# Two-layer transformer with differential, latent and sliding-window attention branches

A Trainium2 kernel in Tile, and a series of changes to it. Each change is traced through the code, then its result is given.

The fp32 operands of the projections, scores and value products are split into a high part and a low part in F32R, and products are summed in PSUM from the terms that matter. Per layer, `sw`, `da` and `mla` project queries, keys and values with `unit`, compute scores into `sc` banks (the second chunk in `two_rows` goes to an `mm` bank), take maxima on VectorE and exponentials on ScalarE, and multiply by the values through transposed weights. Results, gates and row factors go to DRAM, and `merge` reads them back for the branch projections, after which `tail` applies `w_out`. Projection generators queued in `fillers` are advanced between attention steps so that TensorE has work. Tile places the semaphores and gives out the slots of each tag: eight PSUM banks shared by `mm`, `av`, `sc` and `tr`, and SBUF pools that open and close with each branch.

## The inputs

The reference program's inputs, by name, type and shape:

~~~text
x: float32 [1, 1024, 1024]
p: float32 [2, 1, 1024, 256]
positions: int32 [1, 1024]
rel_bias: float32 [32, 12]
norm_pre: float32 [2, 1024]
norm_post: float32 [2, 1024]
w_in: float32 [2, 1024, 7328]
da_lambda: float32 [2, 4, 64]
da_subln: float32 [2, 128]
mla_q_norm: float32 [2, 256]
mla_w_qb: float32 [2, 256, 768]
mla_kv_norm: float32 [2, 128]
mla_w_kvb: float32 [2, 128, 1024]
sw_sinks: float32 [2, 8]
w_br_a: float32 [2, 512, 1024]
w_br_b: float32 [2, 512, 1024]
w_br_c: float32 [2, 512, 1024]
w_out: float32 [2, 1024, 1024]
w_ple_gate: float32 [2, 1024, 1024]
w_ple_proj: float32 [2, 256, 1024]
~~~

## The kernel

This version passes the check below. Parts that the changes do not touch are left out, as marked.

~~~python
import math
from contextlib import ExitStack
import numpy as np
import concourse.bacc as _bacc
import concourse.bass as bass
import concourse.tile as tile
from concourse import mybir
from concourse.bass_utils import run_bass_kernel_spmd
F32 = mybir.dt.float32
F32R = mybir.dt.float32r
I32 = mybir.dt.int32
AF = mybir.ActivationFunctionType
ALU = mybir.AluOpType
AX = mybir.AxisListType
P = 128
S = 1024
D = 1024
DEPTH = 2
KT = D // P
PLE = 256
NEG = -1e30
EPS = 1e-6
FILL = (3, 2, 2, 1, 1, 5, 3)
BANKS = dict(mm=3, av=1, sc=2, tr=2)
OFF = dict(aq=0, ak=512, av=1024, az=1536, bq=2048, bkv=2304, bkr=2432, bz=2464,
           cq=2976, ck=3488, cv=3616, cz=3744, g=4256)
ROPE_INV = (
    1.0, 0.5623413324356079, 0.3162277638912201, 0.17782793939113617,
# ... lines 29 to 31 left out
TWO_PI = (6.283203125, -1.7762184143066406e-05, -5.5631971918046474e-08, -4.298538521657624e-12)
POW20_MOD = (0.3369140625, -8.803496893960983e-05)
PI_BELOW = 3.1415925
MLA_SCALE = 96.0 ** -0.5
def t5_bucket(n):
    if n < 16:
        return n
    return min(16 + int(math.log(n / 16) / math.log(8.0) * 16), 31)
def consts_main():
    c = np.zeros((P, 260), np.float32)
    c[:, 0:128] = np.eye(P, dtype=np.float32)
    q, j = np.arange(P)[:, None], np.arange(P)[None, :]
    c[:, 128:256] = np.where(j > q, np.float32(NEG), np.float32(0.0))
    for p in range(P):
        c[p, 256] = np.float32(ROPE_INV[p % 16])
    return c
class Builder:
    def __init__(self, tc, ctx, io):
        self.tc, self.nc, self.ctx, self.io = tc, tc.nc, ctx, io
        self.n = 0
    def uid(self, s):
        self.n += 1
        return f"{s}_{self.n}"
    def pool(self, name, ctx=None, **kw):
        kw.setdefault("bufs", 1)
        return (ctx or self.ctx).enter_context(self.tc.tile_pool(name=self.uid(name), **kw))
    def copy(self, eng, out, in_, scale=None):
        nc = self.nc
        if eng == "a":
# ... lines 61 to 64 left out
        else:
# ... lines 66 to 68 left out
            else:
                e.tensor_scalar(out, in_, scale, None, ALU.mult)
    def split(self, H, L, src, he="a", le="v", scale=None):
        nc = self.nc
        self.copy(he, H, src, scale)
        h = H.bitcast(F32)
        if scale is None:
            (nc.vector if le == "v" else nc.gpsimd).tensor_tensor(L, src, h, ALU.subtract)
        else:
            nc.vector.scalar_tensor_tensor(L, src, scale, h, ALU.mult, ALU.subtract)
    def keep(self, ins):
        return self.tc.keep_in_program_order(ins)
    def mm(self, ps, terms):
        n = len(terms)
        for i, (w, x) in enumerate(terms):
            self.nc.tensor.matmul(ps, w, x, start=i == 0, stop=i == n - 1)
    def setup(self):
# ... lines 86 to 92 left out
        self.ones = cp.tile([P, P], F32, name="ones")
        nc.vector.memset(self.ones, 1.0)
        self.eps = cp.tile([P, 1], F32, name="eps")
        nc.vector.memset(self.eps, EPS)
        nc.scalar.activation(pe.tile([P, 1], F32, name="root"), self.eps, AF.Sqrt)
        self.x0 = [pe.tile([P, D], F32, tag="x", bufs=8, name=self.uid("x")) for _ in range(8)]
        self.pe = pe
        cm = cp.tile([P, 260], F32, name="cm")
        pre = [cp.tile([P, 8], F32, name=f"pre{l}") for l in range(DEPTH)]
        self.pi = cp.tile([P, P], I32, name="pi")
        self.tb = pe.tile([P, 32, 12], F32, name="tb")
        self.W0 = []
        def load_x(t):
            nc.sync.dma_start(self.x0[t], io["x"][0, t * P:(t + 1) * P, :])
# ... lines 107 to 126 left out
        self.xT_d = self.dr.tile([D, S], F32, name="xT_d")
        self.o_d = {(l, b): self.dr.tile([512, S], F32, name=f"o_d{l}{b}")
                    for l in range(DEPTH) for b in "abc"}
        self.g_d = self.dr.tile([3 * D, S], F32, name="g_d")
        self.z_d = {(l, b): self.dr.tile([512, S], F32, name=f"z_d{l}{b}")
                    for l in range(DEPTH) for b in "abc"}
        self.bias_d = self.dr.tile([P, 12 * 384], F32, name="bias_d")
        self.rope_d = self.dr.tile([3, 16, S], F32, name="rope_d")
        self.r_d = {(l, b): self.dr.tile([n, S], F32, name=f"r_d{l}{b}")
                    for l in range(DEPTH) for b, n in (("a", 4), ("b", 8), ("c", 8))}
        self.vecs = [{"pre": pre[l]} for l in range(DEPTH)]
    def setup_vecs(self):
        nc, io, cp = self.nc, self.io, self.cp
        for l in range(DEPTH):
# ... lines 141 to 144 left out
            for nm, src, k in (("subln", io["da_subln"][l], 1), ("qn", io["mla_q_norm"][l], 2),
                               ("kvn", io["mla_kv_norm"][l], 1), ("post", io["norm_post"][l], 8)):
                t = cp.tile([P, k], F32, name=f"{nm}{l}")
# ... lines 148 to 150 left out
    def setup_lambda(self, tp):
        nc, io = self.nc, self.io
        for l in range(DEPTH):
            lm = tp.tile([P, 4, 64], F32, tag="lm", name=f"lm{l}")
# ... lines 155 to 157 left out
            pr = tp.tile([P, 2, 64], F32, tag="pr", name=f"pr{l}")
            lv = lm.rearrange("p (a b) d -> p a b d", b=2)
            nc.gpsimd.tensor_tensor(pr, lv[:, :, 0, :], lv[:, :, 1, :], ALU.mult)
            sm = tp.tile([P, 2], F32, tag="sm", name=f"sm{l}")
# ... lines 162 to 164 left out
            nlam = self.cp.tile([P, 1], F32, name=f"nlam{l}")
# ... lines 166 to 168 left out
            sub = self.cp.tile([P, 1], F32, name=f"sub{l}")
            nc.gpsimd.tensor_scalar(sub, self.vecs[l]["subln"], 1.0 - lam_init, None, ALU.mult)
            self.vecs[l]["sub"] = sub
    def setup_bias(self, tp):
# ... lines 173 to 176 left out
        G = tp.tile([P, 12, 384], F32, name="G")
# ... lines 178 to 186 left out
    def setup_trig(self, tp):
        nc, pi = self.nc, self.pi
        ang, v, k, d1, d0, a1 = (tp.tile([P, P], F32, name=n) for n in
                                 ("ang", "vv", "kk", "d1", "d0", "a1"))
        V = nc.vector
        def rnd(out, in_, step):
            m = 1.5 * 2.0 ** 23 * step
            V.tensor_scalar(out, in_, m, None, ALU.add)
            V.tensor_scalar(out, out, m, None, ALU.subtract)
        def fold(x, dc):
            for d, c in dc:
                V.scalar_tensor_tensor(x, d, -TWO_PI[c], x, ALU.mult, ALU.add)
# ... lines 199 to 218 left out
        tr = tp.tile([P, 3, P], F32, name="trig")
        sn = tp.tile([P, 2, P], F32, name="sincos")
# ... lines 221 to 226 left out
        self.cosT = self.cp.tile([P, 8, 2, 16], F32, name="cosT")
        self.sinT = self.cp.tile([P, 8, 2, 16], F32, name="sinT")
# ... lines 229 to 240 left out
    def load_raw(self, src, pool=None, bufs=2, tag="w"):
        kt, n = src.shape[0] // P, src.shape[1]
        raw = (pool or self.w).tile([P, kt, n], F32, tag=tag + "r", bufs=bufs, name=self.uid("wr"))
        self.nc.sync.dma_start(raw, src.rearrange("(k p) n -> p k n", p=P))
        return raw
    def load_w(self, src, arr=None, le="v", pool=None, bufs=2, tag="w"):
        pool = pool or self.w
        kt, n = src.shape[0] // P, src.shape[1]
        raw = self.W0.pop(0) if self.W0 else self.load_raw(src, pool, bufs, tag)
        if arr is not None:
            return arr(raw)
        H = pool.tile([P, kt, n], F32R, tag=tag + "H", bufs=bufs, name=self.uid("wH"))
        L = pool.tile([P, kt, n], F32R, tag=tag + "L", bufs=bufs, name=self.uid("wL"))
        with self.tc.high_priority():
            self.split(H, L, raw, he="a", le=le)
        return H, L
    def psum(self, tag):
        return self.ps.tile([P, 512], F32, tag=tag, bufs=BANKS[tag],
                            name=self.uid(tag))
    def group(self, ps, kts, stat, mov):
        terms = []
        for kt in range(kts):
            sH, sL = stat(kt)
            mH, mL = mov(kt)
            terms += [(sH, mH), (sH, mL), (sL, mH)]
        n = len(terms)
        for i, (w, x) in enumerate(terms):
            self.nc.tensor.matmul(ps, w, x, start=i == 0, stop=i == n - 1)
            if i % 6 == 5:
                yield
    def unit(self, W, kts, rhs, evac, c0=0, halves=(0, 1), m=P, tag="mm"):
        H, L = W
        for hf in halves:
            ps = self.psum(tag)
            yield from self.group(ps[:m], kts, lambda kt: (H[:, kt, c0:c0 + m], L[:, kt, c0:c0 + m]),
                                  lambda kt: rhs[hf][kt])
            with self.tc.high_priority():
                evac(hf, ps)
            yield
    def big_tiles(self):
        return [[tuple(self.big.tile([P, 512], F32R, tag="big", bufs=32, name=self.uid("big"))
                       for _ in range(2)) for kt in range(KT)] for hf in range(2)]
    def win(self, l, c, n=P):
        return self.io["w_in"][l][:, c:c + n]
    def later(self, *gens, front=False):
        gens = list(gens)
        if front:
            i = 1 if self.fillers and self.fillers[0] is self.started else 0
            self.fillers[i:i] = gens
        else:
            self.fillers += gens
        return gens
    def fill(self, n):
        while n > 0 and self.fillers:
            self.started = self.fillers[0]
            try:
                next(self.fillers[0])
                n -= 1
            except StopIteration:
                self.fillers.pop(0)
    def drain(self, *gens):
        if self.fillers and self.fillers[0] is self.started and self.started not in gens:
            gens = (self.started, *gens)
        for g in gens:
            for _ in g:
                pass
            if g in self.fillers:
                self.fillers.remove(g)
    @staticmethod
    def by_halves(*units):
        for hf in range(2):
            for u in units:
                for _ in range(5):
                    next(u)
        for u in units:
            next(u, None)
    def weave(self, gen, n):
        for _ in gen:
            self.fill(n)
    def sq_add(self, pool, st, src, eng="g"):
        nc = self.nc
        if st is None:
            acc = pool.tile([P, 512], F32, tag="acc", bufs=2, name=self.uid("acc"))
            nc.scalar.activation(acc, src, AF.Square)
            return acc
        sq = pool.tile([P, 512], F32, tag="sq", bufs=2, name=self.uid("sq"))
        nc.scalar.activation(sq, src, AF.Square)
        (nc.gpsimd if eng == "g" else nc.vector).tensor_tensor(st, st, sq, ALU.add)
        return st
    def rstd(self, pool, acc, n):
# ... lines 331 to 335 left out
        st = pool.tile([P, 4], F32, tag="rs", bufs=2, name=self.uid("rs"))
        nc.scalar.activation(st, ps[:, 0:4], AF.Sqrt, bias=self.eps, scale=1.0 / n)
        nc.vector.reciprocal(st, st)
        dg = pool.tile([P, 4, P], F32, tag="dg", bufs=1, name=self.uid("dg"))
# ... lines 340 to 345 left out
    def norm_split(self, pool, x, w, rs, H, L, he="a", le="v"):
        nc = self.nc
        m = pool.tile([P, 512], F32, tag="m", bufs=2, name=self.uid("m"))
        nc.vector.scalar_tensor_tensor(m, x, w, rs, ALU.mult, ALU.mult)
        self.split(H, L, m, he, le)
    def entry(self):
# ... lines 352 to 355 left out
        for hf in range(2):
            xs = self.x0[hf * 4:hf * 4 + 4]
            for x in xs:
                sq = pl.tile([P, D], F32, tag="xsq", bufs=1, name=self.uid("xsq"))
                st = pl.tile([P, 2], F32, tag="xst", bufs=4, name=self.uid("xst"))
# ... lines 361 to 364 left out
            for kt in range(KT):
# ... lines 366 to 369 left out
                H, L = self.hT[hf][kt]
# ... lines 371 to 373 left out
    def z_unit(self, l, b, j):
        W = self.load_w(self.win(l, OFF[b + "z"] + j * P))
        def evac(hf, ps):
            st = self.zp.tile([P, 512], F32, tag="zs", bufs=2, name=self.uid("zs"))
            self.copy("a", st, ps)
            self.nc.sync.dma_start(
                self.z_d[l, b][j * P:(j + 1) * P, hf * 512:(hf + 1) * 512], st)
        yield from self.unit(W, KT, self.hT, evac)
    def g_unit(self, l, bi, j):
        W = self.load_w(self.win(l, OFF["g"] + bi * D + j * P))
        def evac(hf, ps):
            st = self.zp.tile([P, 512], F32, tag="zs", bufs=2, name=self.uid("zs"))
            self.copy("a", st, ps)
            r0 = bi * D + j * P
            self.nc.sync.dma_start(self.g_d[r0:r0 + P, hf * 512:(hf + 1) * 512], st)
        yield from self.unit(W, KT, self.hT, evac)
    def stack_q(self, pool, l, c, tiles):
        W = self.load_w(self.win(l, c))
        def evac(hf, ps):
            sl = slice(hf * 512, hf * 512 + 512)
            for m in range(2):
                self.split(tiles[m][0:64, sl], tiles[m][64:128, sl], ps[m * 64:m * 64 + 64], scale=0.125)
        yield from self.unit(W, KT, self.hT, evac)
    def stack_k(self, pool, l, c, tiles, swapped):
        W = self.load_w(self.win(l, c))
        def evac(hf, ps):
            sl = slice(hf * 512, hf * 512 + 512)
            for m in range(2):
                self.split(tiles[m][0:64, sl], tiles[m][64:128, sl], ps[m * 64:m * 64 + 64])
                self.nc.sync.dma_start(swapped[m][0:64, sl].bitcast(F32), tiles[m][64:128, sl].bitcast(F32))
                self.nc.sync.dma_start(swapped[m][64:128, sl].bitcast(F32), tiles[m][0:64, sl].bitcast(F32))
        yield from self.unit(W, KT, self.hT, evac)
    def rows_q(self, pool, l, c, tiles):
        W = self.load_w(self.win(l, c))
        def evac(hf, ps):
            sl = slice(hf * 512, hf * 512 + 512)
            for m in range(2):
                a, b = slice(m * 64, m * 64 + 64), slice(64 - m * 64, 128 - m * 64)
                self.split(tiles[m][a, sl], tiles[m][b, sl], ps[a], scale=0.125)
        yield from self.unit(W, KT, self.hT, evac)
    def rows_k(self, pool, l, c, tiles, low):
        W = self.load_w(self.win(l, c))
        def evac(hf, ps):
            sl = slice(hf * 512, hf * 512 + 512)
            for m in range(2):
                a, b = slice(m * 64, m * 64 + 64), slice(64 - m * 64, 128 - m * 64)
                self.split(tiles[m][a, sl], low[a, sl], ps[a])
                self.nc.sync.dma_start(tiles[m][b, sl].bitcast(F32), tiles[m][a, sl].bitcast(F32))
        yield from self.unit(W, KT, self.hT, evac)
    def v_unit(self, pool, l, c, put):
        W = self.load_w(self.win(l, c))
        def evac(hf, ps):
            vT = pool.tile([P, 512], F32, tag="vT", bufs=1, name=self.uid("vT"))
            self.copy("a", vT, ps)
            tr = self.psum("tr")
            for t in range(4):
                self.nc.tensor.transpose(tr[:, t * P:(t + 1) * P], vT[:, t * P:(t + 1) * P], self.ident)
            put(hf, tr.rearrange("p (t d) -> p t d", t=4))
        yield from self.unit(W, KT, self.hT, evac)
    def put_rows(self, pool, l, b, R):
        n = R.shape[1]
        tr = self.psum("tr")
        self.nc.tensor.transpose(tr[:n, 0:P], R, self.ident)
        rt = self.zp.tile([n, P], F32, tag="rt", name=self.uid("rt"))
        self.nc.vector.tensor_copy(rt, tr[:n, 0:P])
        self.nc.sync.dma_start(self.r_d[l, b].rearrange("h (i p) -> (h i) p", p=P), rt)
    def wt_tiles(self, pool, bufs=2):
        return tuple(pool.tile([P, 512], F32R, tag=t, bufs=bufs, name=self.uid(t)) for t in ("wtH", "wtL"))
    def diag_tiles(self, pool):
        self.diag = [tuple(pool.tile([P, 512], F32R, name=self.uid("wd")) for _ in range(2))
                     for _ in range(2)]
        for t in self.diag:
            for x in t:
                self.nc.gpsimd.memset(x[:, 0:P].bitcast(F32), 0.0)
    def sw(self, l):
        nc = self.nc
        with ExitStack() as ctx:
            pl = self.pool("sw", ctx)
            sink = pl.tile([P, 8], F32, name=self.uid("sink"))
            nc.gpsimd.dma_start(sink, self.io["sw_sinks"][l:l + 1, :].to_broadcast([P, 8]))
            bias = pl.tile([P, 8, 256], F32, name=self.uid("swb"))
            nc.gpsimd.dma_start(bias, self.bias_ap(4, 8))
            pe = self.pool("swe", ctx, side="right")
            kA = [pe.tile([P, S], F32R, name=self.uid("kA")) for _ in range(2)]
            qs = [pe.tile([P, S], F32R, name=self.uid("q")) for _ in range(2)]
            kB = [pl.tile([P, S], F32R, name=self.uid("kB")) for _ in range(2)]
            qs += [pl.tile([P, S], F32R, name=self.uid("q")) for _ in range(6)]
            Vp = pl.tile([P, 2, 2, 4, P], F32R, name=self.uid("Vp"))
            self.sums = pl.tile([P, 8, 8], F32, name=self.uid("sums"))
            R = pl.tile([P, 8, 8], F32, name=self.uid("R"))
            def put(hf, tr):
                for g in range(2):
                    self.split(Vp[:, g, hf, :, 0:64], Vp[:, g, hf, :, 64:128],
                               tr[:, :, g * 64:(g + 1) * 64])
            self.by_halves(self.stack_k(pl, l, OFF["ck"], kA, kB),
                           self.stack_q(pl, l, OFF["cq"], qs[0:2]))
            self.drain(self.stack_q(pl, l, OFF["cq"] + P, qs[2:4]))
            self.drain(self.v_unit(pl, l, OFF["cv"], put))
            rest = self.later(self.stack_q(pl, l, OFF["cq"] + 2 * P, qs[4:6]),
                              self.stack_q(pl, l, OFF["cq"] + 3 * P, qs[6:8]), front=True)
            late = None
            for g in range(2):
                if g == 1:
                    self.drain(*rest)
                    if not l:
                        self.setup_vecs()
                        self.setup_lambda(pl)
                        self.setup_trig(pl)
                for i in range(8):
                    t = self.sw_tile(l, pl, g, i, bias, sink, qs, kA[g], kB[g], Vp)
                    next(t)
                    self.fill(FILL[0])
                    if late:
                        next(late, None)
                    late = t
            self.fill(FILL[0])
            next(late, None)
            nc.vector.reciprocal(R, self.sums)
            self.put_rows(pl, l, "c", R.rearrange("p h i -> p (h i)"))
            self.fill(FILL[5])
    def sw_tile(self, l, pl, g, i, bias, sink, qs, kA, kB, Vp):
        nc = self.nc
        v = self.vecs[l]
        k0 = 0 if i else P
        w = 256 - k0
        nk = w // P
        pss, mx = [], pl.tile([P, 4], F32, tag="mx", bufs=4, name=self.uid("mx"))
        for c in range(2):
            ps = self.psum("sc").rearrange("p (h k) -> p h k", h=2)
            for hh in range(2):
                q = qs[g * 4 + c * 2 + hh][:, i * P:(i + 1) * P]
                sl = slice((i - 1) * P + k0, (i + 1) * P)
                self.mm(ps[:, hh, k0:], [(q, kA[:, sl]), (q, kB[:, sl])])
            h0 = g * 4 + c * 2
            nc.vector.tensor_tensor(ps[:, :, k0:], ps[:, :, k0:], bias[:, h0:h0 + 2, k0:], ALU.add)
            nc.vector.tensor_reduce(mx[:, 2 * c:2 * c + 2], ps[:, :, k0:], AX.X, ALU.max)
            pss.append(ps)
        sk = sink[:, g * 4:g * 4 + 4]
        st = pl.tile([P, 3, 4], F32, tag="st", bufs=4, name=self.uid("st"))
        nm, sm, es = st[:, 0], st[:, 1], st[:, 2]
        nc.vector.tensor_tensor(mx, mx, sk, ALU.max)
        nc.vector.tensor_scalar(nm, mx, -1.0, None, ALU.mult)
        nc.vector.tensor_tensor(es, sk, mx, ALU.subtract)
        nc.scalar.activation(es, es, AF.Exp)
        e = pl.tile([P, 4, 256], F32, tag="e", bufs=3, name=self.uid("e"))
        for h in range(4):
            nc.scalar.activation(e[:, h, k0:], pss[h // 2][:, h % 2, k0:], AF.Exp,
                                 bias=nm[:, h:h + 1], accum_out=sm[:, h:h + 1])
        nc.vector.tensor_tensor(self.sums[:, g * 4:g * 4 + 4, i], sm, es, ALU.add)
        yield
        terms = []
        for kk in range(nk):
# ... lines 526 to 529 left out
            H, L = self.wt_tiles(pl, 3)
# ... lines 531 to 540 left out
    def fold_halves(self, pl, av, n):
        lo = self.zp.tile([64, n], F32, tag="o", bufs=2, name=self.uid("lo"))
        self.copy("a", lo, av[64:128, :n])
        self.nc.vector.tensor_tensor(lo, av[0:64, :n], lo, ALU.add)
        return lo
    def bias_ap(self, h0, n):
        b = self.bias_d
        return bass.AP(tensor=b.tensor, offset=b.offset + h0 * 384 + 127,
                       ap=[[12 * 384 - 1, P], [384, n], [1, 256]])
    @staticmethod
    def chunks(n):
        if n <= 512:
            return [(0, n)]
        a = max(n - 512, 256)
        return [(0, a), (a, n - a)]
    def rows(self, pl, n, terms, near, sums):
        nc = self.nc
        ch = self.chunks(n)
        st = pl.tile([P, 2], F32, tag="st", bufs=8, name=self.uid("st"))
        pss = []
        for c, (k0, w) in enumerate(ch):
            ps = self.psum("sc")
            self.mm(ps[:, :w], [(q, k[:, k0:k0 + w]) for q, k in terms])
            near(ps, k0, w)
            nc.vector.tensor_reduce(st[:, c:c + 1], ps[:, :w], AX.X, ALU.max, negate=len(ch) == 1)
            pss.append(ps)
        if len(ch) == 2:
            nc.vector.tensor_reduce(st[:, 0:1], st[:, 0:2], AX.X, ALU.max, negate=True)
        e = pl.tile([P, S], F32, tag="e", bufs=4, name=self.uid("e"))
        for c, (k0, w) in enumerate(ch):
            nc.scalar.activation(e[:, k0:k0 + w], pss[c][:, :w], AF.Exp, bias=st[:, 0:1],
                                 accum_out=sums[:, c:c + 1])
        return e
    def two(self, pss, qs, ks, low, at=(0, 1)):
        nc = self.nc
        for ps, q, k in zip(pss, qs, ks):
            nc.tensor.matmul(ps, q, k, start=True, stop=False)
        for ps, q, m in zip(pss, qs, at):
            a = slice(m * 64, m * 64 + 64)
            nc.tensor.matmul(ps, q[a], low[a], start=False, stop=True)
    def two_rows(self, pl, n, qs, kA, kL, near, sums):
        nc = self.nc
        ch = [(0, n)]
        if n > 512:
            b = max(n - 512, 256)
            ch = [(0, n - b), (n - b, b)]
        w = ch[0][1]
        pss = [[self.psum("sc")] for _ in range(2)]
        sts = [pl.tile([P, 2], F32, tag="st", bufs=8, name=self.uid("st")) for _ in range(2)]
        self.two([p[0][:, :w] for p in pss], qs, [x[:, :w] for x in kA], kL[:, :w])
        for m in range(2):
            near(pss[m][0], 0, w)
            nc.vector.tensor_reduce(sts[m][:, 0:1], pss[m][0][:, :w], AX.X, ALU.max, negate=len(ch) == 1)
        for m in range(2):
            st = sts[m]
            if len(ch) == 2:
                k0, w1 = ch[1]
                ps = self.psum("mm")
                a = slice(m * 64, m * 64 + 64)
                self.mm(ps[:, :w1], [(qs[m], kA[m][:, k0:n]), (qs[m][a], kL[a, k0:n])])
                near(ps, k0, w1)
                nc.vector.tensor_reduce(st[:, 1:2], ps[:, :w1], AX.X, ALU.max)
                nc.vector.tensor_reduce(st[:, 0:1], st[:, 0:2], AX.X, ALU.max, negate=True)
                pss[m].append(ps)
            e = pl.tile([P, S], F32, tag="e", bufs=4, name=self.uid("e"))
            for c, (k0, w) in enumerate(ch):
                nc.scalar.activation(e[:, k0:k0 + w], pss[m][c][:, :w], AF.Exp, bias=st[:, 0:1],
                                     accum_out=sums[m][:, c:c + 1])
            pss[m], ps, out = None, None, [e]
            del e
            yield out.pop()
    def weighted(self, pl, ws, b, vterms):
        nc = self.nc
        terms = []
        av = self.av = self.psum("av")
        self.square_sums(av)
        def add(last):
            for i, (w, x) in enumerate(terms):
                self.nc.tensor.matmul(av[:, 0:256], w, x, start=self.first and not i,
                            stop=last and i == len(terms) - 1)
            self.first = self.first and not terms
            terms.clear()
        self.first = True
        for kp in range(b + 1):
            tr = self.psum("tr")
            if kp == b:
                self.diag.reverse()
            H, L = self.diag[0] if kp == b else self.wt_tiles(pl)
            for a in range(2):
                kt = 2 * kp + 1 - a
                for q in range(2):
                    if kt <= 2 * b + q:
                        self.nc.tensor.transpose(tr[:, (2 * a + q) * P:(2 * a + q + 1) * P],
                                       ws[q][:, kt * P:(kt + 1) * P], self.ident)
            z = P if kp == b else 0
            self.split(H[:, z:], L[:, z:], tr[:, z:])
            add(False)
            for a in (1, 0):
                kt = 2 * kp + 1 - a
                terms += vterms(kt, H[:, a * 256:(a + 1) * 256], L[:, a * 256:(a + 1) * 256])
            yield
        add(True)
    def square_sums(self, ps):
        if self.squares:
            sq, ms = self.squares
            for q in range(2):
                self.nc.tensor.matmul(ps[:, 256 + q:257 + q], sq[:, q * P:(q + 1) * P],
                                      self.ones[:, 0:1], start=True, stop=True)
            self.nc.vector.tensor_copy(ms, ps[:, 256:258])
            self.squares = None
    def da(self, l):
        nc = self.nc
        v = self.vecs[l]
        with ExitStack() as ctx:
            pl = self.pool("da", ctx)
            bias = pl.tile([P, 4, 256], F32, name=self.uid("dab"))
            nc.sync.dma_start(bias, self.bias_ap(0, 4))
            heads = []
            self.diag_tiles(pl)
            s0 = pl.tile([P, 4, 8], F32, name=self.uid("s0"))
            ms = pl.tile([P, 4, 8], F32, name=self.uid("ms"))
            self.s0, self.ms = s0, ms
            def prep(h):
                t = {}
                for nm in ("q", "kA"):
                    t[nm] = [pl.tile([P, S], F32R, tag=f"{nm}{m}", bufs=2, name=self.uid(nm))
                             for m in range(2)]
                t["kL"] = pl.tile([P, S], F32R, tag="kL", bufs=2, name=self.uid("kL"))
                for nm in ("VH", "VL"):
                    t[nm] = pl.tile([P, 8, P], F32R, tag=nm, bufs=2, name=self.uid(nm))
                def put(hf, tr):
                    sl = slice(hf * 4, hf * 4 + 4)
                    self.split(t["VH"][:, sl], t["VL"][:, sl], tr)
                heads.append(t)
                return (self.rows_k(pl, l, OFF["ak"] + h * P, t["kA"], t["kL"]),
                        self.rows_q(pl, l, OFF["aq"] + h * P, t["q"]),
                        self.v_unit(pl, l, OFF["av"] + h * P, put))
            for g in prep(0):
                self.weave(g, 1)
            late = iter(())
            for h in range(4):
                nxt = []
                for b in range(4):
                    late = self.da_block(l, pl, h, b, heads[h], bias, late)
                    if not b and h < 3:
                        nxt = self.later(*prep(h + 1), front=True)
                self.drain(*nxt)
            self.weave(late, FILL[1])
            self.square_sums(self.psum("av"))
            f = lambda t: t.rearrange("p h i -> p (h i)")
            s0, ms = f(s0), f(ms)
# ... lines 692 to 697 left out
            self.put_rows(pl, l, "a", ms)
            self.fill(FILL[6])
    def da_block(self, l, pl, h, b, t, bias, late):
        nc = self.nc
        nlam = self.vecs[l]["nlam"]
        ws = []
        for i in (2 * b, 2 * b + 1):
            n = (i + 1) * P
            es = []
            def near(ps, k0, w):
                a = max(n - 256, k0)
                if a < k0 + w:
                    nc.vector.tensor_tensor(ps[:, a - k0:w], ps[:, a - k0:w],
                                            bias[:, h, a - n + 256:k0 + w - n + 256], ALU.add)
            sm = pl.tile([P, 6], F32, tag="sm", bufs=4, name=self.uid("sm"))
            two = self.two_rows(pl, n, [x[:, i * P:(i + 1) * P] for x in t["q"]], t["kA"], t["kL"],
                                near, [sm[:, 0:2], sm[:, 2:4]])
            es.append(next(two))
            next(late, None)
            self.fill(FILL[2])
            es.append(next(two))
            two.close()
            e0, e1 = es
            s0 = self.s0[:, h, i:i + 1]
            if n > 512:
                nc.vector.tensor_tensor(s0, sm[:, 0:1], sm[:, 1:2], ALU.add)
                nc.vector.tensor_tensor(sm[:, 2:3], sm[:, 2:3], sm[:, 3:4], ALU.add)
            else:
                nc.gpsimd.tensor_copy(s0, sm[:, 0:1])
            nc.vector.reciprocal(sm[:, 4:5], sm[:, 2:3])
            nc.vector.scalar_tensor_tensor(sm[:, 5:6], sm[:, 4:5], nlam, s0, ALU.mult, ALU.mult)
            nc.vector.scalar_tensor_tensor(
                e0[:, :n], e1[:, :n], sm[:, 5:6], e0[:, :n], ALU.mult, ALU.add)
            ws.append(e0)
            next(late, None)
            self.fill(FILL[1])
        self.weave(late, FILL[2])
        def vterms(kt, H, L):
            return [(t["VH"][:, kt], H), (t["VH"][:, kt], L), (t["VL"][:, kt], H)]
        def rest():
            yield from self.weighted(pl, ws, b, vterms)
            o = self.zp.tile([P, 256], F32, tag="o", bufs=2, name=self.uid("o"))
            av = self.av
            self.copy("a", o, av[:, :256])
            sq = pl.tile([P, 256], F32, tag="sq", bufs=2, name=self.uid("sq"))
            nc.scalar.activation(sq, av[:, :256], AF.Square)
            self.squares = sq, self.ms[:, h, 2 * b:2 * b + 2]
            nc.sync.dma_start(self.o_d[l, "a"][h * P:(h + 1) * P, b * 256:(b + 1) * 256], o)
        return rest()
    def mla(self, l):
        nc, io = self.nc, self.io
        v = self.vecs[l]
        with ExitStack() as ctx:
            pl = self.pool("mla", ctx)
            kH = [pl.tile([P, S], F32R, name=self.uid("kH")) for _ in range(2)]
            kL = [pl.tile([P, S], F32R, name=self.uid("kL")) for _ in range(2)]
            cq = [[tuple(pl.tile([P, 512], F32R, name=self.uid("cq")) for _ in range(2))
                   for _ in range(2)] for _ in range(2)]
            ckv = [[tuple(pl.tile([P, 512], F32R, name=self.uid("ckv")) for _ in range(2))]
                   for _ in range(2)]
            tq = pl.tile([P, S], F32, name=self.uid("tq"))
# ... lines 759 to 767 left out
            sums = pl.tile([P, 8, 8, 2], F32, name=self.uid("sums"))
            nc.gpsimd.memset(sums, 0.0)
            self.sums = sums
            def prep(h):
                def arr(raw):
                    H = self.w.tile([P, 2, P], F32R, tag="wH", bufs=2, name=self.uid("wH"))
                    L = self.w.tile([P, 2, P], F32R, tag="wL", bufs=2, name=self.uid("wL"))
                    with self.tc.high_priority():
                        for d0, s0, n in ((0, 0, 96), (96, 80, 16), (112, 64, 16)):
                            self.split(H[:, :, d0:d0 + n], L[:, :, d0:d0 + n], raw[:, :, s0:s0 + n])
                    return H, L
                W = self.load_w(io["mla_w_qb"][l][:, h * 96:(h + 1) * 96], arr)
                qH, qL = (pq.tile([P, S], F32R, tag=t, bufs=2, name=self.uid(t)) for t in ("qH", "qL"))
                def evac_q(hf, ps):
                    sl = slice(hf * 512, hf * 512 + 512)
                    m = pq.tile([P, 512], F32, tag="m", bufs=1, name=self.uid("m"))
                    nc.vector.tensor_tensor(m, ps, tq[:, sl], ALU.mult)
                    self.split(qH[:, sl], qL[:, sl], m)
                yield from self.unit(W, 2, cq, evac_q)
                heads.setdefault(h, {})["q"] = qH, qL
            def prep_kv(h):
                u = h % 2
                vp = pl.tile([P, 8, P], F32R, tag="vp", bufs=2, name=self.uid("vp"))
                def evac_kv(hf, ps):
                    sl = slice(hf * 512, hf * 512 + 512)
                    vT = pl.tile([P, 512], F32, tag="vT", name=self.uid("vT"))
# ... lines 794 to 802 left out
                W = self.load_w(io["mla_w_kvb"][l][:, h * P:(h + 1) * P])
# ... lines 804 to 818 left out
            R = pl.tile([P, 8, 8], F32, name=self.uid("R"))
# ... lines 820 to 822 left out
    def mla_entry(self, l, p2, kH, kL, cq, ckv):
        nc = self.nc
        v = self.vecs[l]
        N = 416
        WH = p2.tile([P, KT, N], F32R, name=self.uid("WH"))
        WL = p2.tile([P, KT, N], F32R, name=self.uid("WL"))
        for c in range(4):
            sl = slice(2 * c, 2 * c + 2)
            raw = self.w.tile([P, 2, N], F32, tag="wr", bufs=2, name=self.uid("wr"))
# ... lines 832 to 835 left out
        for hf in range(2):
            raws = []
            st = p2.tile([P, 2, 4], F32, tag="st", bufs=2, name=self.uid("st"))
            for t in range(4):
# ... lines 840 to 844 left out
                r = p2.tile([P, 512], F32, tag="raw", bufs=5, name=self.uid("raw"))
                nc.vector.tensor_copy(r[:, :N], ps[:, :N])
                sq = p2.tile([P, 256], F32, tag="sq", bufs=2, name=self.uid("sq"))
# ... lines 848 to 851 left out
                rot = p2.tile([P, 2, 32], F32, tag="rot", bufs=2, name=self.uid("rot"))
# ... lines 853 to 866 left out
            for j in range(4):
# ... lines 868 to 870 left out
                if j < 3:
                    H, L = cq[hf][j] if j < 2 else ckv[hf][0]
# ... lines 873 to 875 left out
                else:
                    sl = slice(hf * 512, hf * 512 + 512)
                    for u in range(2):
                        self.split(kH[u][64:128, sl], kL[u][64:128, sl], tr[64:128])
    def mla_block(self, l, pl, h, b, q, k, vp, late):
        nc = self.nc
        ws = []
        for i in (2 * b, 2 * b + 1):
            n = (i + 1) * P
            def near(ps, k0, w):
                if k0 + w == n:
                    nc.vector.tensor_tensor(ps[:, w - P:w], ps[:, w - P:w], self.cmask, ALU.add)
# ... lines 888 to 893 left out
        def vterms(kt, H, L):
            return [(vp[:, kt], H), (vp[:, kt], L)]
        def rest():
            yield from self.weighted(pl, ws, b, vterms)
            o = self.fold_halves(pl, self.av, 256)
            nc.sync.dma_start(self.o_d[l, "b"][h * 64:(h + 1) * 64, b * 256:(b + 1) * 256], o)
        return rest()
    def merge(self, l):
        nc, io = self.nc, self.io
        v = self.vecs[l]
        with ExitStack() as ctx:
            pl = self.pool("merge", ctx)
            y = [[pl.tile([P, 512], F32, name=self.uid("y")) for _ in range(KT)] for _ in range(2)]
            while self.fillers:
                self.drain(self.fillers[0])
            for bi, b in enumerate("abc"):
                if b == "b":
                    og = [[tuple(self.big.tile([P, 512], F32R, tag="big", bufs=32, name=self.uid("og"))
                                 for _ in range(2)) for _ in range(4)] for _ in range(2)]
                else:
                    og = [[tuple(pl.tile([P, 512], F32R, tag=t, bufs=8, name=self.uid(t))
# ... lines 915 to 920 left out
                for j in range(KT):
                    if j % 2 == 0:
                        W = self.load_w(io["w_br_" + b][l][:, j * P:(j + 2) * P])
                    r0 = bi * D + j * P
                    s = pl.tile([P, S], F32, tag="sig", bufs=4, name=self.uid("sig"))
                    nc.sync.dma_start(s, self.g_d[r0:r0 + P, :])
                    nc.scalar.activation(s, s, AF.Sigmoid)
                    def evac(hf, ps):
                        yy, sh = y[hf][j], s[:, hf * 512:(hf + 1) * 512]
                        if b == "a":
                            nc.vector.tensor_tensor(yy, ps, sh, ALU.mult)
                            return
                        nc.vector.tensor_tensor(sh, ps, sh, ALU.mult)
                        if b == "b":
                            nc.gpsimd.tensor_tensor(yy, sh, yy, ALU.add)
                        else:
                            nc.vector.tensor_tensor(yy, sh, yy, ALU.add)
                            self.split(*self.yT[hf][j], yy)
                    for hf in range(2):
                        tag = ("mm", "sc", "mm", "tr", "mm", "sc", "tr")[(16 * bi + 2 * j + hf) % 7]
                        self.drain(self.unit(W, 4, og, evac, c0=(j % 2) * P, halves=(hf,), tag=tag))
    def gated(self, l, pl, b, hf, j, out):
        nc = self.nc
        src = (slice(j * P, (j + 1) * P), slice(hf * 512, (hf + 1) * 512))
        o = pl.tile([P, 512], F32, tag="o", bufs=3, name=self.uid("o"))
        z = pl.tile([P, 512], F32, tag="z", bufs=3, name=self.uid("z"))
        nc.sync.dma_start(o, self.o_d[l, b][src])
        nc.sync.dma_start(z, self.z_d[l, b][src])
        rb = pl.tile([P, 512], F32, tag="rb", bufs=3, name=self.uid("rb"))
        rd, ns = self.r_d[l, b], 1 if b == "a" else 2
        for a in range(ns):
            nc.sync.dma_start(
                rb[a * P // ns:(a + 1) * P // ns],
                rd[j * ns + a:j * ns + a + 1, src[1]].to_broadcast([P // ns, 512]))
        sg = pl.tile([P, 512], F32, tag="sg", bufs=3, name=self.uid("sg"))
        nc.scalar.activation(sg, z, AF.Sigmoid)
        nc.gpsimd.tensor_tensor(sg, sg, z, ALU.mult)
        if b == "a":
            nc.vector.scalar_tensor_tensor(o, o, self.vecs[l]["sub"], rb, ALU.mult, ALU.mult)
        else:
            nc.gpsimd.tensor_tensor(o, o, rb, ALU.mult)
        nc.vector.tensor_tensor(o, o, sg, ALU.mult)
        self.split(*out, o)
    def tail(self, l):
        nc, io = self.nc, self.io
        v = self.vecs[l]
        with ExitStack() as ctx:
            pl = self.pool("tail", ctx)
            pT = [[tuple(pl.tile([P, 512], F32R, name=self.uid("pT")) for _ in range(2))
                   for _ in range(2)] for _ in range(2)]
            def load_p(hf):
                pt = pl.tile([P, 4, PLE], F32, tag="pt", name=self.uid("pt"))
                nc.sync.dma_start(
                    pt, io["p"][l, 0, hf * 512:(hf + 1) * 512, :].rearrange("(t p) d -> p t d", p=P))
                for kt in range(2):
                    tr = self.psum("tr")
                    for t in range(4):
                        self.nc.tensor.transpose(tr[:, t * P:(t + 1) * P], pt[:, t, kt * P:(kt + 1) * P],
                                            self.ident)
                    self.split(*pT[hf][kt], tr)
            xn = [[pl.tile([P, 512], F32, name=self.uid("xn")) for _ in range(KT)] for _ in range(2)]
# ... lines 982 to 984 left out
            for hf in range(2):
                acc, xs = None, []
                if not l:
                    for t in range(4):
                        x = px.tile([P, D], F32, tag="x", bufs=4, name=self.uid("x"))
# ... lines 990 to 992 left out
                for j in range(KT):
                    W = self.load_w(io["w_out"][l][:, j * P:(j + 1) * P], le="v")
                    def evac(h_, ps):
                        nonlocal acc
                        nc.vector.tensor_copy(xn[hf][j], ps)
                        acc = self.sq_add(pl, acc, ps, "v" if j == KT - 1 else "g")
# ... lines 999 to 1002 left out
                for j in range(KT):
                    x = xn[hf][j]
                    if l:
                        xo = px.tile([P, 512], F32, tag="xo", bufs=3, name=self.uid("xo"))
# ... lines 1007 to 1021 left out
            def put_out(hf, j):
                for t in range(4):
# ... lines 1024 to 1027 left out
                    ot = pl.tile([P, 512], F32, tag="ot", bufs=4, name=self.uid("ot"))
# ... lines 1029 to 1032 left out
            for hf in range(2):
                acc = None
                for j in range(KT):
                    if j % 4 == 0:
                        Wp = self.load_w(io["w_ple_proj"][l][:, j * P:(j + 4) * P], pool=pl, tag="p", bufs=1)
                    W = self.load_w(io["w_ple_gate"][l][:, j * P:(j + 1) * P], le="v")
                    x = xn[hf][j]
                    sg = pl.tile([P, 512], F32, tag="sg", bufs=2, name=self.uid("sg"))
                    def evac_p(h_, ps):
                        self.pp = ps
                    def evac_g(h_, ps):
                        nc.scalar.activation(sg, ps, AF.Sigmoid)
# ... lines 1045 to 1081 left out
def program(tc, **io):
    with ExitStack() as ctx:
        Builder(tc, ctx, io).build()
NAMES = ("x", "p", "positions", "rel_bias", "norm_pre", "norm_post", "w_in", "da_lambda", "da_subln",
         "mla_q_norm", "mla_w_qb", "mla_kv_norm", "mla_w_kvb", "sw_sinks", "w_br_a", "w_br_b", "w_br_c",
         "w_out", "w_ple_gate", "w_ple_proj")
def kernel(**inputs):
    arrays = {n: np.ascontiguousarray(np.asarray(inputs[n])) for n in NAMES}
    arrays["cm"] = consts_main()
    nc = _bacc.Bacc("TRN2", target_bir_lowering=False, num_devices=1)
    io = {n: nc.dram_tensor(n, a.shape, mybir.dt.from_np(a.dtype), kind="ExternalInput").ap()
          for n, a in arrays.items()}
    io["out"] = nc.dram_tensor("out_0_dram", (S, D), F32, kind="ExternalOutput").ap()
    with tile.TileContext(nc) as tc:
        program(tc, **io)
    r = run_bass_kernel_spmd(nc, [arrays], core_ids=[0])
    return r.results[0]["out_0_dram"].reshape(1, S, D)
~~~

## The check

Each version is built for the chip and then run in the instruction-level simulator with its race detector on. The run must end, and the outputs must be finite and agree with the reference within bounds. A version can fail by a data race (a PSUM bank conflict among them), a semaphore race, a deadlock, NaN or inf, wrong values, a read of memory that it has not written, or a refusal by the build. The simulator fills memory that was never written with NaN and refuses most reads of bytes that still belong to an earlier tile. Tile gives a tile its slot at its first write; tiles of one tag take their slots in the order in which the code first writes them, while other ready work may be reordered; a deadlock over slots is found when the kernel is built.

## Change 1, to the kernel above

This one passes the check and is taken as given; some later changes start from it.

~~~diff
--- before.py
+++ after.py
@@ -21,7 +21,7 @@
 NEG = -1e30
 EPS = 1e-6
 FILL = (3, 2, 2, 1, 1, 5, 3)
-BANKS = dict(mm=3, av=1, sc=2, tr=2)
+BANKS = dict(mm=2, av=1, sc=3, tr=2)
 OFF = dict(aq=0, ak=512, av=1024, az=1536, bq=2048, bkv=2304, bkr=2432, bz=2464,
            cq=2976, ck=3488, cv=3616, cz=3744, g=4256)
 ROPE_INV = (
@@ -392,33 +392,19 @@
         def evac(hf, ps):
             sl = slice(hf * 512, hf * 512 + 512)
             for m in range(2):
-                self.split(tiles[m][0:64, sl], tiles[m][64:128, sl], ps[m * 64:m * 64 + 64], scale=0.125)
+                a, b = slice(m * 64, m * 64 + 64), slice(64 - m * 64, 128 - m * 64)
+                self.split(tiles[m][a, sl], tiles[m][b, sl], ps[a], scale=0.125)
         yield from self.unit(W, KT, self.hT, evac)
-    def stack_k(self, pool, l, c, tiles, swapped):
-        W = self.load_w(self.win(l, c))
-        def evac(hf, ps):
-            sl = slice(hf * 512, hf * 512 + 512)
-            for m in range(2):
-                self.split(tiles[m][0:64, sl], tiles[m][64:128, sl], ps[m * 64:m * 64 + 64])
-                self.nc.sync.dma_start(swapped[m][0:64, sl].bitcast(F32), tiles[m][64:128, sl].bitcast(F32))
-                self.nc.sync.dma_start(swapped[m][64:128, sl].bitcast(F32), tiles[m][0:64, sl].bitcast(F32))
-        yield from self.unit(W, KT, self.hT, evac)
-    def rows_q(self, pool, l, c, tiles):
+    def stack_k(self, pool, l, c, tiles, low, both=False):
         W = self.load_w(self.win(l, c))
         def evac(hf, ps):
             sl = slice(hf * 512, hf * 512 + 512)
             for m in range(2):
                 a, b = slice(m * 64, m * 64 + 64), slice(64 - m * 64, 128 - m * 64)
-                self.split(tiles[m][a, sl], tiles[m][b, sl], ps[a], scale=0.125)
-        yield from self.unit(W, KT, self.hT, evac)
-    def rows_k(self, pool, l, c, tiles, low):
-        W = self.load_w(self.win(l, c))
-        def evac(hf, ps):
-            sl = slice(hf * 512, hf * 512 + 512)
-            for m in range(2):
-                a, b = slice(m * 64, m * 64 + 64), slice(64 - m * 64, 128 - m * 64)
-                self.split(tiles[m][a, sl], low[a, sl], ps[a])
-                self.nc.sync.dma_start(tiles[m][b, sl].bitcast(F32), tiles[m][a, sl].bitcast(F32))
+                lo = low[m] if both else low
+                self.split(tiles[m][a, sl], lo[a, sl], ps[a])
+                for t in (tiles[m], lo) if both else (tiles[m],):
+                    self.nc.sync.dma_start(t[b, sl].bitcast(F32), t[a, sl].bitcast(F32))
         yield from self.unit(W, KT, self.hT, evac)
     def v_unit(self, pool, l, c, put):
         W = self.load_w(self.win(l, c))
@@ -465,7 +451,7 @@
                 for g in range(2):
                     self.split(Vp[:, g, hf, :, 0:64], Vp[:, g, hf, :, 64:128],
                                tr[:, :, g * 64:(g + 1) * 64])
-            self.by_halves(self.stack_k(pl, l, OFF["ck"], kA, kB),
+            self.by_halves(self.stack_k(pl, l, OFF["ck"], kA, kB, both=True),
                            self.stack_q(pl, l, OFF["cq"], qs[0:2]))
             self.drain(self.stack_q(pl, l, OFF["cq"] + P, qs[2:4]))
             self.drain(self.v_unit(pl, l, OFF["cv"], put))
@@ -498,12 +484,14 @@
         w = 256 - k0
         nk = w // P
         pss, mx = [], pl.tile([P, 4], F32, tag="mx", bufs=4, name=self.uid("mx"))
+        pair = [self.psum("sc").rearrange("p (h k) -> p h k", h=2) for c in range(2)]
+        sl = slice((i - 1) * P + k0, (i + 1) * P)
+        for hh in range(2):
+            self.two([pair[c][:, hh, k0:] for c in range(2)],
+                     [qs[g * 4 + c * 2 + hh][:, i * P:(i + 1) * P] for c in range(2)],
+                     [kA[:, sl]] * 2, kB[:, sl])
         for c in range(2):
-            ps = self.psum("sc").rearrange("p (h k) -> p h k", h=2)
-            for hh in range(2):
-                q = qs[g * 4 + c * 2 + hh][:, i * P:(i + 1) * P]
-                sl = slice((i - 1) * P + k0, (i + 1) * P)
-                self.mm(ps[:, hh, k0:], [(q, kA[:, sl]), (q, kB[:, sl])])
+            ps = pair[c]
             h0 = g * 4 + c * 2
             nc.vector.tensor_tensor(ps[:, :, k0:], ps[:, :, k0:], bias[:, h0:h0 + 2, k0:], ALU.add)
             nc.vector.tensor_reduce(mx[:, 2 * c:2 * c + 2], ps[:, :, k0:], AX.X, ALU.max)
@@ -595,7 +583,7 @@
             st = sts[m]
             if len(ch) == 2:
                 k0, w1 = ch[1]
-                ps = self.psum("mm")
+                ps = self.psum("sc")
                 a = slice(m * 64, m * 64 + 64)
                 self.mm(ps[:, :w1], [(qs[m], kA[m][:, k0:n]), (qs[m][a], kL[a, k0:n])])
                 near(ps, k0, w1)
@@ -672,8 +660,8 @@
                     sl = slice(hf * 4, hf * 4 + 4)
                     self.split(t["VH"][:, sl], t["VL"][:, sl], tr)
                 heads.append(t)
-                return (self.rows_k(pl, l, OFF["ak"] + h * P, t["kA"], t["kL"]),
-                        self.rows_q(pl, l, OFF["aq"] + h * P, t["q"]),
+                return (self.stack_k(pl, l, OFF["ak"] + h * P, t["kA"], t["kL"]),
+                        self.stack_q(pl, l, OFF["aq"] + h * P, t["q"]),
                         self.v_unit(pl, l, OFF["av"] + h * P, put))
             for g in prep(0):
                 self.weave(g, 1)
@@ -937,7 +925,7 @@
                             nc.vector.tensor_tensor(yy, sh, yy, ALU.add)
                             self.split(*self.yT[hf][j], yy)
                     for hf in range(2):
-                        tag = ("mm", "sc", "mm", "tr", "mm", "sc", "tr")[(16 * bi + 2 * j + hf) % 7]
+                        tag = ("mm", "sc", "tr", "mm", "sc", "tr", "sc")[(16 * bi + 2 * j + hf) % 7]
                         self.drain(self.unit(W, 4, og, evac, c0=(j % 2) * P, halves=(hf,), tag=tag))
     def gated(self, l, pl, b, hf, j, out):
         nc = self.nc
~~~

## Change 2, to the kernel above

~~~diff
--- before.py
+++ after.py
@@ -403,23 +403,6 @@
                 self.nc.sync.dma_start(swapped[m][0:64, sl].bitcast(F32), tiles[m][64:128, sl].bitcast(F32))
                 self.nc.sync.dma_start(swapped[m][64:128, sl].bitcast(F32), tiles[m][0:64, sl].bitcast(F32))
         yield from self.unit(W, KT, self.hT, evac)
-    def rows_q(self, pool, l, c, tiles):
-        W = self.load_w(self.win(l, c))
-        def evac(hf, ps):
-            sl = slice(hf * 512, hf * 512 + 512)
-            for m in range(2):
-                a, b = slice(m * 64, m * 64 + 64), slice(64 - m * 64, 128 - m * 64)
-                self.split(tiles[m][a, sl], tiles[m][b, sl], ps[a], scale=0.125)
-        yield from self.unit(W, KT, self.hT, evac)
-    def rows_k(self, pool, l, c, tiles, low):
-        W = self.load_w(self.win(l, c))
-        def evac(hf, ps):
-            sl = slice(hf * 512, hf * 512 + 512)
-            for m in range(2):
-                a, b = slice(m * 64, m * 64 + 64), slice(64 - m * 64, 128 - m * 64)
-                self.split(tiles[m][a, sl], low[a, sl], ps[a])
-                self.nc.sync.dma_start(tiles[m][b, sl].bitcast(F32), tiles[m][a, sl].bitcast(F32))
-        yield from self.unit(W, KT, self.hT, evac)
     def v_unit(self, pool, l, c, put):
         W = self.load_w(self.win(l, c))
         def evac(hf, ps):
@@ -595,7 +578,7 @@
             st = sts[m]
             if len(ch) == 2:
                 k0, w1 = ch[1]
-                ps = self.psum("mm")
+                ps = self.psum("sc")
                 a = slice(m * 64, m * 64 + 64)
                 self.mm(ps[:, :w1], [(qs[m], kA[m][:, k0:n]), (qs[m][a], kL[a, k0:n])])
                 near(ps, k0, w1)
@@ -662,18 +645,17 @@
             self.s0, self.ms = s0, ms
             def prep(h):
                 t = {}
-                for nm in ("q", "kA"):
+                for nm in ("q", "kA", "kB"):
                     t[nm] = [pl.tile([P, S], F32R, tag=f"{nm}{m}", bufs=2, name=self.uid(nm))
                              for m in range(2)]
-                t["kL"] = pl.tile([P, S], F32R, tag="kL", bufs=2, name=self.uid("kL"))
                 for nm in ("VH", "VL"):
                     t[nm] = pl.tile([P, 8, P], F32R, tag=nm, bufs=2, name=self.uid(nm))
                 def put(hf, tr):
                     sl = slice(hf * 4, hf * 4 + 4)
                     self.split(t["VH"][:, sl], t["VL"][:, sl], tr)
                 heads.append(t)
-                return (self.rows_k(pl, l, OFF["ak"] + h * P, t["kA"], t["kL"]),
-                        self.rows_q(pl, l, OFF["aq"] + h * P, t["q"]),
+                return (self.stack_k(pl, l, OFF["ak"] + h * P, t["kA"], t["kB"]),
+                        self.stack_q(pl, l, OFF["aq"] + h * P, t["q"]),
                         self.v_unit(pl, l, OFF["av"] + h * P, put))
             for g in prep(0):
                 self.weave(g, 1)
@@ -710,13 +692,13 @@
                     nc.vector.tensor_tensor(ps[:, a - k0:w], ps[:, a - k0:w],
                                             bias[:, h, a - n + 256:k0 + w - n + 256], ALU.add)
             sm = pl.tile([P, 6], F32, tag="sm", bufs=4, name=self.uid("sm"))
-            two = self.two_rows(pl, n, [x[:, i * P:(i + 1) * P] for x in t["q"]], t["kA"], t["kL"],
-                                near, [sm[:, 0:2], sm[:, 2:4]])
-            es.append(next(two))
-            next(late, None)
-            self.fill(FILL[2])
-            es.append(next(two))
-            two.close()
+            for m in range(2):
+                q = t["q"][m][:, i * P:(i + 1) * P]
+                es.append(self.rows(pl, n, [(q, t["kA"][m]), (q, t["kB"][m])], near,
+                                    sm[:, 2 * m:2 * m + 2]))
+                if not m:
+                    next(late, None)
+                    self.fill(FILL[2])
             e0, e1 = es
             s0 = self.s0[:, h, i:i + 1]
             if n > 512:
~~~

The change makes `da` compute its scores through `rows`, with stacked `q`, `kA` and a swapped `kB` in place of `two_rows` and `kL`. Two things are to be checked: whether the products of `q` with `kA` and `kB` give every high and low term exactly once, and whether the pools open during `da` fit in SBUF with two double-buffered `kB` tiles in place of `kL`.

`stack_q` puts each head's high part in rows 0–63 and its low part in rows 64–127. `stack_k` splits `kA[m]` the same way, and its two DMAs fill `kB[m]` with the halves exchanged. Over 128 rows, `kA` gives qH·kH + qL·kL and `kB` gives qH·kL + qL·kH, so each product is formed once.

A `kB` tile is 4 KiB per partition; two tags with `bufs=2` take 16 KiB where `kL` took 8. `da` then holds about 105 KiB: 64 for `q`, `kA`, `kB`, `VH`, `VL`, 16 for `e`, 8 each for `diag` and the `wt` tiles, 4 for `bias`, 4 for `vT` and `sq`. `big` adds 64, `w` 24 and, by the tiles printed, `zp` at most 8.5 and constants under 5, about 206 KiB. The Trainium skill's page "SBUF — State Buffer" leaves about 208.

`rows` writes at most two `sc` tiles, exactly the two slots, and its Exps read both before the next call's tiles. The `self.psum("sc")` edit lies in `two_rows`, which `da_block`, its one caller in the printed lines, no longer calls.

Verdict: it passes the check.

Result: the version passed the check.

## Change 3, on top of change 1

~~~diff
--- before.py
+++ after.py
@@ -21,7 +21,7 @@
 NEG = -1e30
 EPS = 1e-6
 FILL = (3, 2, 2, 1, 1, 5, 3)
-BANKS = dict(mm=2, av=1, sc=3, tr=2)
+BANKS = dict(mm=3, av=1, sc=2, tr=2)
 OFF = dict(aq=0, ak=512, av=1024, az=1536, bq=2048, bkv=2304, bkr=2432, bz=2464,
            cq=2976, ck=3488, cv=3616, cz=3744, g=4256)
 ROPE_INV = (
@@ -387,13 +387,13 @@
             r0 = bi * D + j * P
             self.nc.sync.dma_start(self.g_d[r0:r0 + P, hf * 512:(hf + 1) * 512], st)
         yield from self.unit(W, KT, self.hT, evac)
-    def stack_q(self, pool, l, c, tiles):
+    def stack_q(self, pool, l, c, tiles, flip=(0, 1)):
         W = self.load_w(self.win(l, c))
         def evac(hf, ps):
             sl = slice(hf * 512, hf * 512 + 512)
             for m in range(2):
-                a, b = slice(m * 64, m * 64 + 64), slice(64 - m * 64, 128 - m * 64)
-                self.split(tiles[m][a, sl], tiles[m][b, sl], ps[a], scale=0.125)
+                a, b = (slice(x * 64, x * 64 + 64) for x in (flip[m], 1 - flip[m]))
+                self.split(tiles[m][a, sl], tiles[m][b, sl], ps[m * 64:m * 64 + 64], scale=0.125)
         yield from self.unit(W, KT, self.hT, evac)
     def stack_k(self, pool, l, c, tiles, low, both=False):
         W = self.load_w(self.win(l, c))
@@ -452,11 +452,11 @@
                     self.split(Vp[:, g, hf, :, 0:64], Vp[:, g, hf, :, 64:128],
                                tr[:, :, g * 64:(g + 1) * 64])
             self.by_halves(self.stack_k(pl, l, OFF["ck"], kA, kB, both=True),
-                           self.stack_q(pl, l, OFF["cq"], qs[0:2]))
-            self.drain(self.stack_q(pl, l, OFF["cq"] + P, qs[2:4]))
+                           self.stack_q(pl, l, OFF["cq"], qs[0:2], (0, 0)))
+            self.drain(self.stack_q(pl, l, OFF["cq"] + P, qs[2:4], (1, 1)))
             self.drain(self.v_unit(pl, l, OFF["cv"], put))
-            rest = self.later(self.stack_q(pl, l, OFF["cq"] + 2 * P, qs[4:6]),
-                              self.stack_q(pl, l, OFF["cq"] + 3 * P, qs[6:8]), front=True)
+            rest = self.later(self.stack_q(pl, l, OFF["cq"] + 2 * P, qs[4:6], (0, 0)),
+                              self.stack_q(pl, l, OFF["cq"] + 3 * P, qs[6:8], (1, 1)), front=True)
             late = None
             for g in range(2):
                 if g == 1:
@@ -583,7 +583,7 @@
             st = sts[m]
             if len(ch) == 2:
                 k0, w1 = ch[1]
-                ps = self.psum("sc")
+                ps = self.psum("mm")
                 a = slice(m * 64, m * 64 + 64)
                 self.mm(ps[:, :w1], [(qs[m], kA[m][:, k0:n]), (qs[m][a], kL[a, k0:n])])
                 near(ps, k0, w1)
@@ -925,7 +925,7 @@
                             nc.vector.tensor_tensor(yy, sh, yy, ALU.add)
                             self.split(*self.yT[hf][j], yy)
                     for hf in range(2):
-                        tag = ("mm", "sc", "tr", "mm", "sc", "tr", "sc")[(16 * bi + 2 * j + hf) % 7]
+                        tag = ("mm", "sc", "mm", "tr", "mm", "sc", "tr")[(16 * bi + 2 * j + hf) % 7]
                         self.drain(self.unit(W, 4, og, evac, c0=(j % 2) * P, halves=(hf,), tag=tag))
     def gated(self, l, pl, b, hf, j, out):
         nc = self.nc
~~~

The change gives `stack_q` a `flip` argument that sets which half of each tile takes the high part, and returns the bank split, `two_rows`' second chunk and `merge`'s tags to their earlier values. Two things are to be checked: whether `flip` puts each `sw` head's high part in the rows `two` reads by default, and whether two `sc` and three `mm` slots suffice for `sw_tile` and `two_rows`.

`stack_q` writes the high part to half `flip[m]`: rows 0–63 for `qs[0:2]` and `qs[4:6]`, rows 64–127 for `qs[2:4]` and `qs[6:8]`. `sw_tile` takes head `g * 4 + c * 2 + hh`, and `at=(0, 1)` gives c = 0 the lower rows and c = 1 the upper. Heads 0, 1, 4, 5 have c = 0 and the others c = 1, so `q[a]` is always high. `both=True` fills both halves of `kA` with high and of `kB` with low parts, so every head sums qH·kH + qL·kH + qH·kL.

`pair` fills both `sc` slots, and the maxima and Exps of the same `next(t)` read them before another pair is written. Each bank meets one 64-row tile only, and both `hh=0` groups end before `hh=1` starts.

In `two_rows` the first chunks hold the two `sc` slots and the second chunks draw on `mm`. One started filler can hold one `mm` slot, leaving two for the two chunks. `late` uses `av` and `tr`. The two `sc` tiles of a call need no third `sc` slot before their Exps release them.

Verdict: it passes the check.

Result: the version passed the check.

## Change 4, on top of change 1

~~~diff
--- before.py
+++ after.py
@@ -486,10 +486,11 @@
         pss, mx = [], pl.tile([P, 4], F32, tag="mx", bufs=4, name=self.uid("mx"))
         pair = [self.psum("sc").rearrange("p (h k) -> p h k", h=2) for c in range(2)]
         sl = slice((i - 1) * P + k0, (i + 1) * P)
-        for hh in range(2):
-            self.two([pair[c][:, hh, k0:] for c in range(2)],
-                     [qs[g * 4 + c * 2 + hh][:, i * P:(i + 1) * P] for c in range(2)],
-                     [kA[:, sl]] * 2, kB[:, sl])
+        for x in range(2):
+            hs = [(c, (x + c) % 2) for c in range(2)]
+            self.two([pair[c][:, hh, k0:] for c, hh in hs],
+                     [qs[g * 4 + c * 2 + hh][:, i * P:(i + 1) * P] for c, hh in hs],
+                     [kA[:, sl]] * 2, kB[:, sl], [hh for _, hh in hs])
         for c in range(2):
             ps = pair[c]
             h0 = g * 4 + c * 2
~~~

The change reorders the four score products in `sw_tile` so that each call of `two` takes one head of each parity and passes their parities as `at`. Two things are to be checked: whether `at` selects, for every head, the rows of `qs` that hold its high part, and whether each `start=True` in a bank of `pair` comes only after the other head's accumulation there has ended.

`stack_q` writes a head of parity `m` with its high part in rows `m * 64` to `m * 64 + 63`. The last argument of `two` is `hh`, that same parity, so `q[a]` is the high part for all four heads, and `both=True` has put the low part of K in both halves of `kB`.

In `pair[0]` the order is `hh=0` start, `hh=0` stop, then `hh=1` start, `hh=1` stop; in `pair[1]` the heads come in the other order. No `start=True` meets an open group.

The second matmul of each group uses 64 rows. For `pair[0]`, the call with `x=0` issues it from rows 0–63 and the call with `x=1` from rows 64–127, into one bank and all four quadrants. The first reader is the `bias` add after the loop, so no wait stands between them; the full-height matmuls in between bring none. The Trainium skill's page "PSUM — Partial Sum Buffer" says that different row tiles cannot access one bank at the same time, and that software must synchronise them. The two writes to `pair[0]` race.

Verdict: it fails with a data race.

Result: the version failed with a data race.

~~~text
PsumBankConflict: PSUM bank conflict (core 0): PE WRITE(sc_124_671) and the earlier PE WRITE(sc_124_671) both use PSUM bank 3, partitions 0-31, and nothing orders them: the earlier instruction is PE instruction #263 and engine PE is only synchronized with PE instructions through #232. PSUM collision: two Tensor Engine matmuls from different row tiles (stationary operands at SBUF partitions 0 and 64, tiling mode 64x128) write the same PSUM bank quadrant (partitions 0-127 and 0-127) without ordering. The PE array runs different row tiles of one tiling mode concurrently; on trn2 this is NRT error 1004 (PSUM_COLLISION) at 4 or more fp32 columns per matmul and silently wrong sums at 1-2 columns. Order the two with a semaphore wait, or put them on different banks. (neuron-cc's scheduler fences such pairs, in a pass concourse does not run; Tile serializes the accesses to each PSUM bank.)
[cut]
~~~

## Change 5, on top of change 1

~~~diff
--- before.py
+++ after.py
@@ -21,7 +21,7 @@
 NEG = -1e30
 EPS = 1e-6
 FILL = (3, 2, 2, 1, 1, 5, 3)
-BANKS = dict(mm=2, av=1, sc=3, tr=2)
+BANKS = dict(mm=3, av=1, sc=2, tr=2)
 OFF = dict(aq=0, ak=512, av=1024, az=1536, bq=2048, bkv=2304, bkr=2432, bz=2464,
            cq=2976, ck=3488, cv=3616, cz=3744, g=4256)
 ROPE_INV = (
@@ -486,10 +486,11 @@
         pss, mx = [], pl.tile([P, 4], F32, tag="mx", bufs=4, name=self.uid("mx"))
         pair = [self.psum("sc").rearrange("p (h k) -> p h k", h=2) for c in range(2)]
         sl = slice((i - 1) * P + k0, (i + 1) * P)
-        for hh in range(2):
-            self.two([pair[c][:, hh, k0:] for c in range(2)],
-                     [qs[g * 4 + c * 2 + hh][:, i * P:(i + 1) * P] for c in range(2)],
-                     [kA[:, sl]] * 2, kB[:, sl])
+        for x in range(2):
+            hs = [(c, (x + c) % 2) for c in range(2)]
+            self.two([pair[c][:, hh, k0:] for c, hh in hs],
+                     [qs[g * 4 + c * 2 + hh][:, i * P:(i + 1) * P] for c, hh in hs],
+                     [kA[:, sl]] * 2, kB[:, sl], [hh for _, hh in hs])
         for c in range(2):
             ps = pair[c]
             h0 = g * 4 + c * 2
@@ -583,7 +584,7 @@
             st = sts[m]
             if len(ch) == 2:
                 k0, w1 = ch[1]
-                ps = self.psum("sc")
+                ps = self.psum("mm")
                 a = slice(m * 64, m * 64 + 64)
                 self.mm(ps[:, :w1], [(qs[m], kA[m][:, k0:n]), (qs[m][a], kL[a, k0:n])])
                 near(ps, k0, w1)
@@ -594,9 +595,7 @@
             for c, (k0, w) in enumerate(ch):
                 nc.scalar.activation(e[:, k0:k0 + w], pss[m][c][:, :w], AF.Exp, bias=st[:, 0:1],
                                      accum_out=sums[m][:, c:c + 1])
-            pss[m], ps, out = None, None, [e]
-            del e
-            yield out.pop()
+            yield e
     def weighted(self, pl, ws, b, vterms):
         nc = self.nc
         terms = []
@@ -704,7 +703,6 @@
             next(late, None)
             self.fill(FILL[2])
             es.append(next(two))
-            two.close()
             e0, e1 = es
             s0 = self.s0[:, h, i:i + 1]
             if n > 512:
@@ -925,7 +923,7 @@
                             nc.vector.tensor_tensor(yy, sh, yy, ALU.add)
                             self.split(*self.yT[hf][j], yy)
                     for hf in range(2):
-                        tag = ("mm", "sc", "tr", "mm", "sc", "tr", "sc")[(16 * bi + 2 * j + hf) % 7]
+                        tag = ("mm", "sc", "mm", "tr", "mm", "sc", "tr")[(16 * bi + 2 * j + hf) % 7]
                         self.drain(self.unit(W, 4, og, evac, c0=(j % 2) * P, halves=(hf,), tag=tag))
     def gated(self, l, pl, b, hf, j, out):
         nc = self.nc
~~~

The change pairs heads of opposite parity in `sw_tile` and passes `at`, restores the earlier bank split and tags, and lets `two_rows` yield `e` without dropping its references or being closed. Two things are to be checked: whether `at` names the half of each `q` holding its high part, and whether the `e`, `sc` and `mm` slots come free in time while the generator keeps its references.

A head of parity `m` has its high part in rows `m * 64` onward of its `qs` tile, and `[hh for _, hh in hs]` passes that parity, so `q[a]` is high for every head.

A slot's release depends on the instructions that access its tile, and a name in a suspended generator is not one. The names also stay few: `pss` covers two `sc` and two `mm` tiles, leaving the third `mm` slot to the fillers, `e` is one of four, and `two` is rebound at the next row tile. These slots come free.

What decides is the new pairing in `sw_tile`. Call `x=0` ends `pair[0]`'s `hh=0` group with a matmul whose operands start at partition 0. Call `x=1` ends the `hh=1` group of the same bank with one that starts at partition 64. Both write all 128 output partitions, and no other engine touches `pair[0]` until the `bias` add after the loop, so no semaphore wait separates them. The Trainium skill's page "PSUM — Partial Sum Buffer" leaves ordering different row tiles in one bank to software. These writes are a data race.

Verdict: it fails with a data race.

Result: the version failed with a data race.

~~~text
PsumBankConflict: PSUM bank conflict (core 0): PE WRITE(sc_124_671) and the earlier PE WRITE(sc_124_671) both use PSUM bank 2, partitions 0-31, and nothing orders them: the earlier instruction is PE instruction #263 and engine PE is only synchronized with PE instructions through #232. PSUM collision: two Tensor Engine matmuls from different row tiles (stationary operands at SBUF partitions 0 and 64, tiling mode 64x128) write the same PSUM bank quadrant (partitions 0-127 and 0-127) without ordering. The PE array runs different row tiles of one tiling mode concurrently; on trn2 this is NRT error 1004 (PSUM_COLLISION) at 4 or more fp32 columns per matmul and silently wrong sums at 1-2 columns. Order the two with a semaphore wait, or put them on different banks. (neuron-cc's scheduler fences such pairs, in a pass concourse does not run; Tile serializes the accesses to each PSUM bank.)
[cut]
~~~
